# A change to a kernel

A Trainium2 kernel in raw Bass. Each change is traced through the code before it is run; then its result is given, and at the end why.

## The inputs

From the reference program:

~~~python
D_MODEL = 1024
BATCH = 1
SEQ = 512
DEPTH = 2
DEC_BATCH = 8
DEC_SEQ = 1
PAST_LEN = 512
PAGE_SIZE = 128
D_MIX = D_MODEL
ATTN_WIDTH = D_MIX // 2
CONV_CH = D_MIX - ATTN_WIDTH
HEAD_DIM = 64
N_HEADS = ATTN_WIDTH // (2 * HEAD_DIM)
N_SUB = 2 * N_HEADS
V_DIM = 2 * HEAD_DIM
ROT_DIM = HEAD_DIM // 4
ROPE_THETA = 500000.0
CONV_W = 31
CONV_BUF = CONV_W - 1
N_GROUPS = 4
EXP_PER_GROUP = 4
N_EXPERTS = N_GROUPS * EXP_PER_GROUP
TOP_K = 2
D_EXPERT = D_MODEL // 2
Q_BLOCK = 128
EPS = 1e-6
D_IN = 3 * ATTN_WIDTH + 2 * CONV_CH
kernel_name = 'hymba_diffattn_conformer_hiermoe_step'
_drawn_inputs = setup_inputs
def setup_inputs(seed: int = 0) -> dict:
    key = jax.random.key(seed)
    ks = jax.random.split(key, 32)
    f = jnp.float32
    n_pages = PAST_LEN // PAGE_SIZE
    n_phys = (DEC_BATCH * n_pages * 5) // 4
    nrm = lambda k, shape, s: jax.random.normal(k, shape, f) * s
    perm = jax.random.permutation(ks[5], n_phys)[:DEC_BATCH * n_pages]
    return {
        'x_prompt': nrm(ks[0], (BATCH, SEQ, D_MODEL), 1.0),
        'x_sample': nrm(ks[1], (DEC_BATCH, DEC_SEQ, D_MODEL), 1.0),
        'cache_k': nrm(ks[2], (DEPTH, n_phys, PAGE_SIZE, N_SUB, HEAD_DIM), 1.0),
        'cache_v': nrm(ks[3], (DEPTH, n_phys, PAGE_SIZE, N_HEADS, V_DIM), 1.0),
        'state_conv': nrm(ks[4], (DEPTH, DEC_BATCH, CONV_BUF, CONV_CH), 0.5),
        'page_table': perm.reshape(DEC_BATCH, n_pages).astype(jnp.int32),
        'norm1_g': 1.0 + nrm(ks[6], (DEPTH, D_MODEL), 0.02),
        'w_in': nrm(ks[7], (DEPTH, D_MODEL, D_IN), D_MODEL ** -0.5),
        'q_norm_g': 1.0 + nrm(ks[8], (DEPTH, HEAD_DIM), 0.02),
        'k_norm_g': 1.0 + nrm(ks[9], (DEPTH, HEAD_DIM), 0.02),
        'lam_q1': nrm(ks[10], (DEPTH, HEAD_DIM), 0.1),
        'lam_k1': nrm(ks[11], (DEPTH, HEAD_DIM), 0.1),
        'lam_q2': nrm(ks[12], (DEPTH, HEAD_DIM), 0.1),
        'lam_k2': nrm(ks[13], (DEPTH, HEAD_DIM), 0.1),
        'subln_g': 1.0 + nrm(ks[14], (DEPTH, V_DIM), 0.02),
        'conv_w': nrm(ks[15], (DEPTH, CONV_W, CONV_CH), CONV_W ** -0.5),
        'conv_b': nrm(ks[16], (DEPTH, CONV_CH), 0.02),
        'conv_ln_g': 1.0 + nrm(ks[17], (DEPTH, CONV_CH), 0.02),
        'conv_ln_b': nrm(ks[18], (DEPTH, CONV_CH), 0.02),
        'w_out': nrm(ks[19], (DEPTH, D_MIX, D_MODEL), D_MIX ** -0.5),
        'norm2_g': 1.0 + nrm(ks[20], (DEPTH, D_MODEL), 0.02),
        'w_router_group': nrm(ks[21], (DEPTH, D_MODEL, N_GROUPS), D_MODEL ** -0.5),
        'w_router_expert': nrm(ks[22], (DEPTH, D_MODEL, N_EXPERTS), D_MODEL ** -0.5),
        'w_gate': nrm(ks[23], (DEPTH, N_EXPERTS, D_MODEL, D_EXPERT), D_MODEL ** -0.5),
        'w_up': nrm(ks[24], (DEPTH, N_EXPERTS, D_MODEL, D_EXPERT), D_MODEL ** -0.5),
        'w_down': nrm(ks[25], (DEPTH, N_EXPERTS, D_EXPERT, D_MODEL), D_EXPERT ** -0.5),
    }
def setup_inputs(seed=0):
    import zlib
    import numpy as np
    out = dict(_drawn_inputs(seed))
    spreads = {}
    factors = {'subln_g': 15.433,
     'conv_ln_g': 7.567,
     'conv_ln_b': 16.23,
     'q_norm_g': 4.775,
     'lam_q1': 2.728,
     'lam_k1': 3.981,
     'norm2_g': 7.205}
    for name, (base, spread) in spreads.items():
        noise = np.random.default_rng([zlib.crc32(name.encode()), seed]).standard_normal(out[name].shape)
        drawn = base * np.exp(spread * noise) if base else spread * noise
        out[name] = __import__('jax').numpy.asarray(drawn.astype(out[name].dtype))
    for name, factor in factors.items():
        out[name] = (out[name] * factor).astype(out[name].dtype)
    return out
~~~

## The kernel

This version passes the check below. Parts that the changes do not touch are left out, as marked.

~~~python
import math
from contextlib import ExitStack
import numpy as np
import concourse.bass as bass
from concourse import mybir
ALU = mybir.AluOpType
ACT = mybir.ActivationFunctionType
AX = mybir.AxisListType.X
F32 = mybir.dt.float32
BF16 = mybir.dt.bfloat16
I32 = mybir.dt.int32
U32 = mybir.dt.uint32
P = 128
D = 1024
KC = D // P
SEQ, DEC = 512, 8
# ... lines 17 to 20 left out
HEADS, SUBS, HD, VD = 4, 8, 64, 128
AW = 512
PAGES = 4
N_PHYS = 40
PAST = PAGES * P
# ... lines 26 to 34 left out
SCALE = HD ** -0.5
# ... lines 36 to 73 left out
def const_layout():
    at, out = 0, {}
    for name, width in (("ident", P), ("before", P), ("ones", P), ("causal", P), ("iota", P),
                        ("cos", TILES * ROT), ("sin", TILES * ROT), ("own_seq", DEC * SUBS),
# ... lines 78 to 85 left out
def const_table():
# ... lines 87 to 106 left out
    b, h = np.arange(DEC), np.arange(SUBS)
    own = np.zeros((DEC, DEC, SUBS))
    own[b, b, :] = 1
    put("own_seq", own)
    put("row_seq", own.transpose(1, 2, 0).reshape(DEC * SUBS, DEC))
    pair = np.zeros((DEC, SUBS, DEC, HEADS))
# ... lines 113 to 115 left out
    put("pair", pair.reshape(DEC * SUBS, DEC * HEADS))
# ... lines 117 to 148 left out
def hybrid_step(nc, a, o, x_rows, xn_rows):
# ... lines 150 to 162 left out
    with ExitStack() as ctx:
# ... lines 164 to 169 left out
        ring = sb("ring", [P, SLOTS, KC * AW])
        w_last = sb("w_last", [P, KC * AW])
        v_rows = sb("v_rows", [P, TILES, AW])
        qk_t = sb("qk_t", [P, 2, HEADS, AW])
        u_t = sb("u_t", [P, CH, BUF + SEQ])
        conv = sb("conv", [P, CH, TOK])
        probs = sb("probs", [P, 4, AW])
# ... lines 177 to 182 left out
        pages = x[:, 0:4, :].rearrange("p t n -> p (t n)").rearrange("p (s n) -> p s n", n=AW)
        half4 = x[:, 4, :].rearrange("p (s n) -> p s n", n=AW)
        sig_rows = half4
        q_rep = half4
        att_t = half4
        qk_prod = w_last[:, :].rearrange("p (s g n) -> p s g n", s=2, g=PAGES)
# ... lines 189 to 199 left out
        s_dec = u_t[0:DEC * SUBS, 3, 0:PAST + 1]
# ... lines 201 to 212 left out
        lam_vec = qk_flat[:, 3072:3072 + 4 * HD].rearrange("p (s n) -> p s n", n=HD)
# ... lines 214 to 216 left out
        head_rows = sb("head_rows", [P, 2, HD])
# ... lines 218 to 223 left out
        sc_dec = sb("sc_dec", [P, PAGES, DEC * SUBS])
# ... lines 225 to 233 left out
        sn = sb("sn", [DEC, SUBS])
        sn_x = sb("sn_x", [DEC, DEC * SUBS])
        c_dec = u_t[0:DEC * SUBS, 2, BUF:BUF + 40]
        wide_flat = feat[:, 4:6, :].rearrange("p s n -> p (s n)")[:, 0:DEC * PAGES * DEC * HEADS]
        a_wide = wide_flat.rearrange("p (b g n) -> p b g n", b=DEC, g=PAGES)
# ... lines 239 to 261 left out
        pt = sb("pt", [1, DEC * PAGES], I32)
# ... lines 263 to 272 left out
        slots.append(feat[:, :, :].rearrange("p k n -> p (k n)")[:, 0:KC * AW])
# ... lines 274 to 276 left out
        page_in = [sem(f"page_in{s}") for s in range(8)]
        k_used = sem("k_used")
# ... lines 279 to 310 left out
        rep_ok = sem("rep_ok")
        prod_read = sem("prod_read")
# ... lines 313 to 404 left out
        def _(sp):
# ... lines 406 to 423 left out
            with sp.Fori(0, DEPTH) as l:
# ... lines 425 to 429 left out
                for s, u in enumerate((3, 4, 0, 1, 2)):
                    unit(w_in[bass.ds(l, 1), :, :, u * AW:(u + 1) * AW], s, 0, l)
                unit(w_out[bass.ds(l, 1), :, 0:4, :], 5, 0, l)
                def page(cache, s, i):
                    n = sp.value_load(pt[0:1, bass.ds(i, 1)], min_val=0, max_val=N_PHYS - 1)
                    sp.dma_start(pages[:, s, :], cache[bass.ds(l * N_PHYS + n, 1)].rearrange("a p n -> p (a n)"))\
                        .then_inc(page_in[s], 16)
# ... lines 437 to 440 left out
                with sp.Fori(1, 4) as g:
                    for half in range(2):
                        sp.wait_ge(k_used, l * 8 + g * 2 + (half - 1))
                        sp.sem_inc(tick, 1)
                        for j in range(4):
                            page(cache_k, half * 4 + j, g * 8 + (half * 4 + j))
                for half in range(2):
                    sp.wait_ge(k_used, l * 8 + 7 + half)
                    sp.sem_inc(tick, 1)
                    for j in range(4):
                        page(cache_v, half * 4 + j, half * 4 + j)
                sp.wait_ge(prod_read, l * 8 + 10)
# ... lines 453 to 455 left out
                with sp.Fori(1, 4) as g:
                    for half in range(2):
                        sp.wait_ge(v_used, l * 8 + g * 2 + (half - 1))
                        sp.sem_inc(tick, 1)
                        for j in range(4):
                            page(cache_v, half * 4 + j, g * 8 + (half * 4 + j))
# ... lines 462 to 491 left out
                with sp.If(n_spill > 0):
                    sp.wait_ge(dn_ps, l * UNITS + UNITS)
                    sp.sem_inc(tick, 1)
                    with sp.Fori(0, n_spill) as i:
# ... lines 496 to 510 left out
        def _(pe):
# ... lines 512 to 517 left out
            with pe.Fori(0, DEPTH) as l:
# ... lines 519 to 538 left out
                for c in range(CH):
                    if c >= 2:
                        pe.wait_ge(u_ok, l * CH + c - 1)
                    for half in range(2):
                        if c == 0:
                            pe.wait_ge(slot_in[half], l * 16 * loads_of(half) + 16)
                        main, smp = bank[2 * (c % 2) + half], bank[4 + c % 2][:, half * DEC:(half + 1) * DEC]
                        for k in range(KC):
                            w = ring[:, half, k * AW + c * P:k * AW + (c + 1) * P]
                            pe.matmul(main[:, :], w, feat[:, k, 0:SEQ], start=(k == 0), stop=(k == KC - 1))
                            mm = pe.matmul(smp, w, feat[:, k, SEQ:TOK], start=(k == 0), stop=(k == KC - 1))
                        if c == CH - 1:
                            mm.then_inc(slot_used[half], 1)
# ... lines 552 to 562 left out
                def qkv(i):
# ... lines 564 to 571 left out
                    for k in range(KC):
                        for j in range(3):
                            if i == 0 and k == 0:
                                pe.wait_ge(slot_in[2 + j], l * 16 * loads_of(2 + j) + 16)
                            mm = pe.matmul(dst[j][rows_at(t, j), :], feat[:, k, cols(t)],
                                           ring[:, 2 + j, k * AW:(k + 1) * AW], start=(k == 0), stop=(k == KC - 1))
                            if i == TILES - 1 and k == KC - 1:
                                mm.then_inc(slot_used[2 + j], 1)
                    if i == TILES - 1:
                        pe.wait_ge(rep_ok, l * DEC + 6)
# ... lines 582 to 591 left out
                def spread(b):
# ... lines 593 to 595 left out
                    else:
                        pe.wait_ge(rep_ok, l * DEC + b)
# ... lines 598 to 663 left out
                def sampled_scores():
                    pe.wait_ge(dec_in, l + 1)
                    pe.sem_inc(pe_tick, 1)
                    for g in range(PAGES):
                        turn(bank[5][0:DEC * SUBS, g * P:(g + 1) * P], sc_dec[:, g, :], P)
                    pe.matmul(bank[7][0:DEC * SUBS, 0:1], sn_x[:, :], ones[0:DEC, 0:1], start=True, stop=True)\
                        .then_inc(dec_s, 1)
                def sampled_weights():
                    pe.wait_ge(dec_c, l + 1)
                    for g in range(PAGES):
# ... lines 674 to 681 left out
                def sampled_values(b):
                    for j in range(PAGES):
                        slot = (b % 2) * PAGES + j
                        pe.wait_ge(page_in[slot], l * 128 + (b // 2) * 16 + 80)
                        mm = pe.matmul(bank[5][32 * j:32 * j + DEC * HEADS, :], a_wide[:, b, j, :], pages[:, slot, :],
                                       start=(b == 0 and j > 0), stop=(b == DEC - 1))
                    mm.then_inc(v_used, 1)
                pe.wait_ge(rep_ok, l * DEC + DEC)
# ... lines 690 to 740 left out
                def project(t, ks):
# ... lines 742 to 755 left out
                    for k in ks:
                        w = ring[:, 5, :] if k < 4 else w_last
                        for j in range(2):
                            mm = pe.matmul(bank[2 * (t % 2) + j][rows_at(t, j), :], feat[:, k, cols(t)],
                                           w[:, (k % 4) * D + j * AW:(k % 4) * D + (j + 1) * AW],
# ... lines 761 to 879 left out
                with pe.If(n_spill > 0):
                    pe.wait_ge(y_ok, l * 2 * UNITS + 2 * UNITS + 1)
                    pe.sem_inc(pe_tick, 1)
                    with pe.Fori(0, n_spill) as i:
# ... lines 884 to 914 left out
        def _(act):
# ... lines 916 to 918 left out
            with act.Fori(0, DEPTH) as l:
# ... lines 920 to 924 left out
                act.dma_start(head_rows[:, :, :].rearrange("p s n -> p (s n)"),
                              a["heads"][at_l, 0:2 * HD].to_broadcast([P, 2 * HD])).then_inc(params_in, 16)
                act.dma_start(lam_vec.rearrange("p s n -> p (s n)"),
                              a["heads"][at_l, 2 * HD:].to_broadcast([P, 4 * HD])).then_inc(params_in, 16)
# ... lines 929 to 942 left out
                for t in (0, 1, SAMPLE):
                    n = rows_of[t]
                    junk = feat[0:n, 2 * (t % 2):2 * (t % 2) + 2, 0:AW]
                    last = act.activation(junk, x[0:n, t, :].rearrange("p (s n) -> p s n", s=2), ACT.Square,
# ... lines 947 to 961 left out
                    act.activation(u_last, bank[5][0:BUF, :], ACT.Copy)
                    act.activation(u_new, bank[6][0:DEC, :], ACT.Copy).then_inc(ut_ok, 1)
                    act.wait_ge(ut_ok, l + 1)
                    act.dma_start(o["conv_prompt"][at_l].rearrange("a b w c -> (a b w) c"), u_last).then_inc(u_out, 16)
                    act.dma_start(o["conv_sample"][at_l].rearrange("a b w c -> (a b) w c")[:, BUF - 1, :], u_new)\
                        .then_inc(u_out, 16)
                    act.dma_start(o["conv_sample"][at_l].rearrange("a b w c -> (a b) w c")[:, 0:BUF - 1, :],
                                  a["state_conv"][at_l].rearrange("a b w c -> (a b) w c")[:, 1:BUF, :])\
                        .then_inc(u_out, 16)
                def squares(i):
                    t = order[i]
                    n = rows_of[t]
                    act.wait_ge(qkv_ps, l * TILES + i + 1)
                    if i >= 1:
                        act.wait_ge(qsq_read, l * TILES + i)
                    else:
                        act.wait_ge(st_ps, l + 1)
                    for j in range(2):
                        for h in range(SUBS):
                            act.activation(qk_sq[0:n, j, h * HD:(h + 1) * HD],
                                           bank[2 * (i % 2) + j][rows_at(t, j), h * HD:(h + 1) * HD], ACT.Square,
                                           accum_out=ss[0:n, SUBS * j + h:SUBS * j + h + 1])
                    act.drain()
                    root(rs[0:n, 0:16], ss[0:n, 0:16], 1.0 / HD, n).then_inc(qsq_ok, 1)
                    act.activation(v_rows[0:n, t, :], bank[4][rows_at(t, 2), :], ACT.Copy).then_inc(v_ok, 1)
                    act.wait_ge(v_ok, l * TILES + i + 1)
                    dst = v_sample[at_l] if t == SAMPLE else v_prompt[at_l][:, t]
                    act.dma_start(dst.rearrange("a p n -> (a p) n"), v_rows[0:n, t, :]).then_inc(v_out, 16)
                def keys_out(i):
                    t = order[i]
                    n = rows_of[t]
                    act.wait_ge(qk_ok, l * TILES + i + 1)
                    dst = k_sample[at_l] if t == SAMPLE else k_prompt[at_l][:, t]
                    act.dma_start(dst.rearrange("a p n -> (a p) n"), qk_rows[0:n, 1, :]).then_inc(k_out, 16)
                    if i >= 1:
                        act.wait_ge(qkt_ps, l * SAMPLE + i)
                        if i == 1:
                            act.wait_ge(u_out, l * 48 + 48)
                        for j in range(2):
                            last = act.activation(qk_t[:, j, :, cols(t)],
                                                  bank[5 + j][:, :].rearrange("p (h n) -> p h n", h=HEADS), ACT.Copy)
                        last.then_inc(qkt_ok, 1)
                def replicate(b):
                    act.wait_ge(rep_ps, l * DEC + b + 1)
                    if b >= 2:
                        act.wait_ge(k_used, l * DEC + b - 1)
                    act.activation(q_rep[:, b % 2, :], bank[7][:, :], ACT.Copy).then_inc(rep_ok, 1)
                squares(0)
                keys_out(0)
                squares(1)
                replicate(0)
                rows_of_u()
# ... lines 1014 to 1021 stand in the diff
                keys_out(TILES - 1)
                def exps(n):
                    qt, h = items[n]
                    width = (qt + 1) * P
                    act.wait_ge(max_ok, l * 16 + n + 1)
                    if n == 0:
                        act.wait_ge(k_out, l * 80 + 80)
                    if n >= 2:
                        act.wait_ge(at_ps, l * 16 + n - 1)
                    for j in range(2):
                        last = act.activation(probs[:, 2 * (n % 2) + j, 0:width], bank[2 * (n % 2) + j][:, 0:width],
                                              ACT.Exp, bias=mx[:, n % 2, j:j + 1], scale=SCALE,
                                              accum_out=zs[:, n % 2, j:j + 1])
                    last.then_inc(exp_ok, 1)
                def weights_out(n):
                    qt, h = items[n]
                    width = (qt + 1) * P
                    act.wait_ge(at_ps, l * 16 + n + 1)
                    if n == 0:
                        act.wait_ge(k_used, l * DEC + DEC)
                    if n >= 2:
                        act.wait_ge(pv_ps, l * 16 + n - 1)
                    act.activation(att_t[:, n % 2, 0:width], bank[4][:, 0:width], ACT.Copy).then_inc(at_ok, 1)
                def heads_out(qt):
                    act.wait_ge(ot_ps, l * SAMPLE + qt + 1)
                    act.activation(feat[:, 0:HEADS, cols(qt)], bank[7][:, :].rearrange("p (h n) -> p h n", h=HEADS),
                                   ACT.Copy, scale=vec[:, SUB + 1:SUB + 2]).then_inc(ot_ok, 1)
                exps(0)
                exps(1)
                for n in range(16):
                    weights_out(n)
                    if n + 2 < 16:
                        exps(n + 2)
                    if n == 6:
                        act.wait_ge(dec_m, l + 1)
                        act.activation(s_dec, s_dec, ACT.Exp, bias=small[0:DEC * SUBS, 9:10], scale=SCALE,
                                       accum_out=small[0:DEC * SUBS, 10:11]).then_inc(dec_e, 1)
                    if n % 4 == 2 and n > 4:
                        heads_out(n // 4 - 1)
                act.wait_ge(dec_o, l + 1)
                act.wait_ge(xc_ok, l * 2 + 2)
                for c in range(CH):
                    last = act.activation(feat[:, 4 + c, :], conv[:, c, :], ACT.Square)
                last.then_inc(csq_ok, 1)
                act.activation(o_wide, bank[5][:, :], ACT.Copy).then_inc(dec_w, 1)
                act.wait_ge(var_ps, l + 1)
                act.activation(rs_conv[:, 0:SEQ], bank[2][:, :], ACT.Sqrt, bias=cs("eps"), scale=1.0 / AW)
                act.activation(rs_conv[:, SEQ:TOK], bank[3][:, 0:DEC], ACT.Sqrt, bias=cs("eps"), scale=1.0 / AW)\
                    .then_inc(std_ok, 1)
                heads_out(SAMPLE - 1)
                act.wait_ge(cn_ok, l + 1)
                for c in range(CH):
                    last = act.activation(feat[:, 4 + c, :], conv[:, c, :], ACT.Silu, bias=vec[:, LB + c:LB + c + 1],
                                          scale=vec[:, LG + c:LG + c + 1])
                last.then_inc(cat_ok, 1)
                for t in range(TILES):
                    n = rows_of[t]
                    if t >= 1:
                        act.drain()
                    act.wait_ge(x2_ok, l * TILES + t + 1)
                    act.activation(qk_t[0:n, 0, 0:2, :], x[0:n, t, :].rearrange("p (s n) -> p s n", s=2), ACT.Square,
                                   accum_out=ss[0:n, t:t + 1])
                    act.drain()
                    root(rs[0:n, t:t + 1], ss[0:n, t:t + 1], 1.0 / D, n).then_inc(sq2_ok, 1)
                    act.dma_start(x_rows[t * P:t * P + n, :], x[0:n, t, :]).then_inc(rows_out, 16)
                    act.wait_ge(xn2_ok, l * TILES + t + 1)
                    act.dma_start(xn_rows[t * P:t * P + n, :], x[0:n, t, :]).then_inc(rows_out, 16)
                act.wait_ge(r_d, l * 2 + 1)
                act.activation(pick[:, 2, 0:TILES * GROUPS], pick[:, 1, 0:TILES * GROUPS], ACT.Exp).then_inc(r_e, 1)
                act.wait_ge(r_d, l * 2 + 2)
                act.activation(few[:, 7, :], few[:, 6, :], ACT.Exp).then_inc(r_e, 1)
                def silu(u):
                    act.wait_ge(gu_ps, l * UNITS + u + 1)
                    act.activation(hid[:, u % 2, :], bank[2 + 2 * (u % 2)][:, :], ACT.Silu).then_inc(silu_ok, 1)
                def hidden_out(u):
                    act.wait_ge(ht_ps, l * UNITS + u + 1)
                    act.activation(hid_t[:, u % 2, :, :], bank[6][:, :].rearrange("p (c n) -> p c n", c=FC), ACT.Copy)\
                        .then_inc(ht_ok, 1)
                def y_half(u):
                    act.wait_ge(dn_ps, l * UNITS + u + 1)
                    act.wait_ge(y_add, adds_before(l, max(u - 1, 0)))
                    act.activation(ye[:, u % 2, 0:F], bank[0][:, :], ACT.Copy, scale=gate[:, u:u + 1])\
                        .then_inc(y_ok, 1)
                act.wait_ge(idx_ok, l + 1)
                silu(0)
                for u in range(UNITS):
                    hidden_out(u)
                    if u + 1 < UNITS:
                        silu(u + 1)
                    y_half(u)
                act.wait_ge(spill_ok, l + 1)
                act.sem_inc(act_tick, 1)
                n_spill = act.value_load(sp_i[0:1, 0:1], min_val=0, max_val=MAX_SPILL)
                before = act.value_load(sp_i[0:1, 1:2], min_val=0, max_val=DEPTH * MAX_SPILL)
                with act.If(n_spill > 0):
                    with act.Fori(0, n_spill) as i:
                        m = act.snap(before + i)
                        act.wait_ge(sp_gu, m + 1)
                        act.activation(hid[:, 0, :], bank[2][:, :], ACT.Silu).then_inc(sp_silu, 1)
                        act.wait_ge(sp_ht, m + 1)
                        act.activation(hid_t[:, 0, :, :], bank[6][:, :].rearrange("p (c n) -> p c n", c=FC), ACT.Copy)\
                            .then_inc(sp_htok, 1)
                        act.wait_ge(sp_dn, m + 1)
                        act.activation(ye[:, 0, 0:F], bank[0][:, :], ACT.Copy, scale=gate[:, UNITS:UNITS + 1])\
                            .then_inc(sp_y, 1)
        @block.gpsimd
        def _(pool):
            pool.dma_start(x_rows[0:SEQ, :], a["x_prompt"].rearrange("b s d -> (b s) d")).then_inc(y_add, 16)
            pool.dma_start(x_rows[TOK:TOK + P, :], a["x_prompt"].rearrange("b s d -> (b s) d")[0:P, :])\
# ... lines 1131 to 1146 stand in the diff
                def gather(e):
                    b = e % 2
                    if e >= 2:
                        pool.wait_ge(xt_ps, l * 2 * UNITS + 2 * (e - 2) + 2)
                        pool.sem_inc(pool_tick, 1)
                    pool.indirect_dma_start(out=xe[:, b, :], out_offset=None, in_=xn_rows[:, :],
                                            in_offset=bass.IndirectOffsetOnAxis(ap=rows_g[:, e:e + 1], axis=0),
                                            bounds_check=TOK - 1, oob_is_err=False).then_inc(xe_in[b], 16)
                def add_rows(e):
                    b = e % 2
                    pool.wait_ge(y_ok, l * 2 * UNITS + 2 * e + 3)
                    for i, rows in enumerate(halves_of(e)):
                        pool.wait_ge(y_add, adds_before(l, e) + 16 * i)
                        pool.sem_inc(pool_tick, 1)
                        n, at = (P, UNITS + 1 + e) if i else (rows.stop, e)
                        pool.indirect_dma_start(out=x_rows[:, :],
                                                out_offset=bass.IndirectOffsetOnAxis(ap=rows_g[0:n, at:at + 1], axis=0),
                                                in_=ye[0:n, b, :], in_offset=None, compute_op=ALU.add)\
                            .then_inc(y_add, 16)
                gather(0)
                gather(1)
                gather(2)
                for e in range(UNITS):
                    if e + 3 < UNITS:
                        gather(e + 3)
                    add_rows(e)
                pool.wait_ge(y_add, adds_before(l, UNITS))
                pool.wait_ge(spill_ok, l + 1)
                pool.sem_inc(pool_tick, 1)
                n_spill = pool.value_load(sp_i[0:1, 0:1], min_val=0, max_val=MAX_SPILL)
                before = pool.value_load(sp_i[0:1, 1:2], min_val=0, max_val=DEPTH * MAX_SPILL)
                with pool.If(n_spill > 0):
                    with pool.Fori(0, n_spill) as i:
                        m = pool.snap(before + i)
                        pool.wait_ge(sp_rows, m + 1)
                        pool.sem_inc(pool_tick, 1)
                        pool.indirect_dma_start(
                            out=xe[:, 0, :], out_offset=None, in_=xn_rows[:, :],
                            in_offset=bass.IndirectOffsetOnAxis(ap=rows_g[:, UNITS:UNITS + 1], axis=0),
                            bounds_check=TOK - 1, oob_is_err=False).then_inc(sp_xe, 16)
                        pool.wait_ge(sp_y, m * 2 + 2)
                        pool.sem_inc(pool_tick, 1)
                        pool.indirect_dma_start(
                            out=x_rows[:, :],
                            out_offset=bass.IndirectOffsetOnAxis(ap=rows_g[:, UNITS:UNITS + 1], axis=0),
                            in_=ye[:, 0, :], in_offset=None, compute_op=ALU.add).then_inc(sp_add, 16)
                        pool.wait_ge(sp_add, m * 16 + 16)
                pool.sem_inc(params_go, 1)
                pool.sem_inc(layer_go, 1)
        @block.vector
        def _(v):
            def tt(out, in0, in1, op):
                return v.tensor_tensor(out, in0, in1, op)
# ... lines 1200 to 1215 left out
            v.sem_inc(prod_read, 2)
# ... lines 1217 to 1220 left out
            with v.Fori(0, DEPTH) as l:
                v.wait_ge(x_in, l * 32 + 32)
                for t in (2, 3):
                    v.tensor_tensor_reduce(out=feat[:, 2 * t:2 * t + 2, 0:AW],
# ... lines 1225 to 1238 left out
                v.tensor_tensor_reduce(out=qk_prod[:, 0, 0, 0:HD], in0=lam_vec[:, 0, :], in1=lam_vec[:, 1, :],
                                       scale=1.0, scalar=0.0, op0=ALU.mult, op1=ALU.add, accum_out=small[:, 0:1])
                v.tensor_tensor_reduce(out=qk_prod[:, 0, 1, 0:HD], in0=lam_vec[:, 2, :], in1=lam_vec[:, 3, :],
# ... lines 1242 to 1260 left out
                def convolve(c, first=0, last=(TAPS - 1) // TAPS_STEP):
# ... lines 1262 to 1267 left out
                    with v.Fori(first, last) as g:
                        for i in range(TAPS_STEP):
                            w = g * TAPS_STEP + (i + 1)
                            v.scalar_tensor_tensor(acc, u_t[:, c, bass.ds(w, SEQ)], conv_w[:, c, bass.ds(w, 1)], acc,
                                                   ALU.mult, ALU.add)
                            v.drain()
                def convolve_two(c, first, last):
                    v.drain()
                    if first == 0:
                        for k in (c, c + 1):
                            v.tensor_scalar(conv[:, k, 0:SEQ], u_t[:, k, 0:SEQ], conv_w[:, k, 0:1],
                                            vec[:, CB + k:CB + k + 1], ALU.mult, ALU.add)
                        v.drain()
                    with v.Fori(first, last) as g:
                        for i in range(PAIR_STEP):
                            w = g * PAIR_STEP + (i + 1)
                            for k in (c, c + 1):
                                v.scalar_tensor_tensor(conv[:, k, 0:SEQ], u_t[:, k, bass.ds(w, SEQ)],
                                                       conv_w[:, k, bass.ds(w, 1)], conv[:, k, 0:SEQ], ALU.mult, ALU.add)
                            v.drain()
                def rows_norm(i):
                    t = order[i]
                    n = rows_of[t]
                    v.wait_ge(qsq_ok, l * TILES + i + 1)
                    v.reciprocal(rs[0:n, 0:16], rs[0:n, 0:16])
                    v.drain()
                    if i >= 1:
                        v.wait_ge(k_out, l * 80 + 16 * i)
                    if i >= 2:
                        v.wait_ge(qkt_ps, l * SAMPLE + i - 1)
                    for j in range(2):
                        last = tt(qk_rows[0:n, j, :].rearrange("p (h d) -> p h d", d=HD),
                                  bank[2 * (i % 2) + j][rows_at(t, j), :].rearrange("p (h d) -> p h d", d=HD),
                                  rs[0:n, 8 * j:8 * j + 8].unsqueeze(2).to_broadcast([n, SUBS, HD]), ALU.mult)
                    last.then_inc(qk_free, 1)
                    v.drain()
                    for j in range(2):
                        q4 = qk_rows[0:n, j, :].rearrange("p (h d) -> p h d", d=HD)
                        tt(q4, q4, head_rows[0:n, j:j + 1, :].to_broadcast([n, SUBS, HD]), ALU.mult)
                    v.drain()
                    both = qk_rows[0:n, :, :].rearrange("p s (h d) -> p (s h) d", d=HD)
                    x1, x2 = both[:, :, 0:ROT], both[:, :, ROT:2 * ROT]
                    tab = [cs(name)[0:n, t * ROT:(t + 1) * ROT].unsqueeze(1).to_broadcast([n, 16, ROT])
                           for name in ("cos", "sin")]
                    r = [rope[0:n, j, :].rearrange("p (h d) -> p h d", d=ROT) for j in range(4)]
                    tt(r[0], x1, tab[0], ALU.mult)
                    tt(r[1], x2, tab[1], ALU.mult)
                    tt(r[2], x2, tab[0], ALU.mult)
                    tt(r[3], x1, tab[1], ALU.mult)
                    v.drain()
                    tt(x1, r[0], r[1], ALU.subtract)
                    tt(x2, r[2], r[3], ALU.add)
# ... lines 1320 to 1329 stand in the diff
                    .then_inc(st_ok, 1)
                glu(0)
                convolve(0)
                glu(1)
                glu(2)
                convolve(1, 0, 1)
                glu(3)
                convolve(1, 1)
                v.drain()
                v.wait_ge(st_ps, l + 1)
                for c in range(CH):
                    y = conv[:, c, SEQ:TOK]
                    v.tensor_scalar(y, u_smp[:, c, :], conv_w[:, c, BUF:TAPS], vec[:, CB + c:CB + c + 1],
                                    ALU.mult, ALU.add)
                    v.drain()
                    last = tt(y, y, bank[7][:, c * DEC:(c + 1) * DEC], ALU.add)
                last.then_inc(conv_ok, 1)
                rows_norm(0)
                v.tensor_copy(q_smp, qk_rows[0:DEC, 0, :]).then_inc(q_smp_ok, 1)
                tt(qk_new, qk_rows[0:DEC, 0, :], qk_rows[0:DEC, 1, :], ALU.mult)
                v.drain()
                v.tensor_reduce(sn[:, :], qk_new.rearrange("p (h d) -> p h d", d=HD), AX, ALU.add)
                v.drain()
                tt(sn_x[:, :].rearrange("p (b h) -> p b h", h=SUBS),
                   sn[:, :].unsqueeze(1).to_broadcast([DEC, DEC, SUBS]),
                   cs("own_seq", DEC).rearrange("p (b h) -> p b h", h=SUBS), ALU.mult)
                convolve_two(2, 0, 1)
                rows_norm(1)
                convolve_two(2, 1, 2)
                rows_norm(2)
                score_sums(0)
                score_sums(1)
                convolve_two(2, 2, 3)
                rows_norm(3)
                score_sums(2)
                score_sums(3)
                rows_norm(4)
                score_sums(4)
                score_sums(5)
                v.drain().then_inc(conv_ok, 1)
                def softmax_a(n):
                    qt, h = items[n]
                    width = (qt + 1) * P
                    v.wait_ge(s_ps, l * 16 + n + 1)
                    if n >= 2:
                        v.wait_ge(exp_ok, l * 16 + n - 1)
                    for j in range(2):
                        blk = bank[2 * (n % 2) + j][:, qt * P:width]
                        tt(blk, blk, cs("causal"), ALU.add)
                    v.drain()
                    for j in range(2):
                        v.tensor_reduce(mx[:, n % 2, 2 + j:3 + j], bank[2 * (n % 2) + j][:, 0:width], AX, ALU.max)
# ... lines 1382 to 1390 left out
                    v.tensor_scalar(tmp[:, 2:3], tmp[:, 1:2], zs[:, n % 2, 0:1], small[:, 4:5], ALU.mult, ALU.mult)
                    v.drain()
                    p0, p1 = probs[:, 2 * (n % 2), 0:width], probs[:, 2 * (n % 2) + 1, 0:width]
                    v.scalar_tensor_tensor(p0, p1, tmp[:, 2:3], p0, ALU.mult, ALU.add).then_inc(a_ok, 1)
                def finish_rows(qt):
                    o3 = o_rows.rearrange("p (h n) -> p h n", h=HEADS)
                    v.drain()
                    v.wait_ge(pv_ps, l * 16 + 4 * qt + 4)
                    if qt >= 1:
                        v.wait_ge(ot_ps, l * SAMPLE + qt)
                    tt(o3, bank[6][:, :].rearrange("p (h n) -> p h n", h=HEADS),
                       rz[:, qt % 2, :].unsqueeze(2).to_broadcast([P, HEADS, P]), ALU.mult).then_inc(o_ok, 1)
                    v.drain()
                    tt(o_sq, o_rows, o_rows, ALU.mult)
                    v.drain()
                    v.tensor_reduce(ss[:, 0:4], o_sq.rearrange("p (h n) -> p h n", h=HEADS), AX, ALU.add)
                    v.drain()
                    rsqrt(rs[:, 0:4], ss[:, 0:4], 4, 1.0 / VD)
                    tt(o3, o3, rs[:, 0:4].unsqueeze(2).to_broadcast([P, HEADS, P]), ALU.mult).then_inc(o_ok, 1)
                R = DEC * SUBS
                def centre():
                    v.wait_ge(mean_ps, l * 2 + 1)
                    v.scalar_tensor_tensor(conv[:, :, 0:SEQ], bank[7][:, :].unsqueeze(1).to_broadcast([P, CH, SEQ]),
                                           -1.0 / AW, conv[:, :, 0:SEQ], ALU.mult, ALU.add).then_inc(xc_ok, 1)
                def centre_sampled():
                    v.wait_ge(mean_ps, l * 2 + 2)
                    v.scalar_tensor_tensor(conv[:, :, SEQ:TOK],
                                           bank[7][:, 0:DEC].unsqueeze(1).to_broadcast([P, CH, DEC]),
                                           -1.0 / AW, conv[:, :, SEQ:TOK], ALU.mult, ALU.add).then_inc(xc_ok, 1)
                def sampled_max():
                    v.memset(wide_flat, 0.0)
                    v.wait_ge(dec_s, l + 1)
                    v.tensor_copy(s_dec[:, 0:PAST], bank[5][0:R, :])
                    v.tensor_copy(s_dec[:, PAST:PAST + 1], bank[7][0:R, 0:1])
                    v.drain()
                    v.tensor_reduce(small[0:R, 8:9], s_dec, AX, ALU.max)
                    v.drain()
                    v.tensor_scalar(small[0:R, 9:10], small[0:R, 8:9], -SCALE, None, ALU.mult).then_inc(dec_m, 1)
                def sampled_combine():
                    v.wait_ge(dec_e, l + 1)
                    v.reciprocal(small[0:R, 11:12], small[0:R, 10:11])
                    v.tensor_scalar(small[0:R, 12:13], cs("odd", R), small[0:R, 4:5], cs("even", R), ALU.mult, ALU.add)
                    v.drain()
                    tt(small[0:R, 13:14], small[0:R, 12:13], small[0:R, 11:12], ALU.mult)
                    v.tensor_scalar(c_dec[:, 32:40], cs("row_seq", R), s_dec[:, PAST:PAST + 1], None, ALU.mult)
                    v.drain()
                    v.tensor_scalar(c_dec[:, 0:32], cs("pair", R), small[0:R, 13:14], None, ALU.mult).then_inc(dec_c, 1)
                def sampled_weights_out():
                    v.wait_ge(dec_a, l + 1)
                    for b in range(DEC):
                        own = slice(b * HEADS, (b + 1) * HEADS)
                        v.tensor_copy(a_wide[:, b, :, own], bank[5][:, 0:P].rearrange("p (g n) -> p g n", g=PAGES)[:, :, own])
                    v.tensor_copy(a_new[:, :], bank[5][0:DEC, P:P + 32]).then_inc(dec_ok, 1)
                    v.memset(u_t[:, 3, 0:BUF], 0.0)
                v.wait_ge(ut_ps, l + 1)
                softmax_a(0)
                softmax_a(1)
                for n in range(16):
                    softmax_b(n)
                    if n + 2 < 16:
                        softmax_a(n + 2)
                    if n == 2:
                        score_sums(6)
                    if n == 3:
                        score_sums(7)
                        v.drain().then_inc(dec_in, 1)
                    if n == 6:
                        sampled_max()
                    if n == 7:
                        sampled_combine()
                    if n == 8:
                        sampled_weights_out()
                    if n == 12:
                        centre()
                    if n == 14:
                        centre_sampled()
                    if n % 4 == 0 and n >= 4:
                        finish_rows(n // 4 - 1)
                finish_rows(SAMPLE - 1)
                v.wait_ge(std_ok, l + 1)
                v.reciprocal(rs_conv, rs_conv)
                v.drain()
                tt(conv[:, :, :], conv[:, :, :], rs_conv.unsqueeze(1).to_broadcast([P, CH, TOK]), ALU.mult)\
                    .then_inc(cn_ok, 1)
                v.wait_ge(dec_t, l + 1)
                for h in range(HEADS):
                    v.tensor_copy(o_dec[:, 0, h * DEC:(h + 1) * DEC], bank[4][:, h * 32 + h:(h + 1) * 32:HEADS])
                v.drain()
                tt(o_dec[:, 1, :], o_dec[:, 0, :], o_dec[:, 0, :], ALU.mult).then_inc(dec_q, 1)
                v.wait_ge(dec_r, l + 1)
                rsqrt(o_dec[:, 2, :], bank[5][:, 0:32], 32, 1.0 / VD)
                tt(o_dec[:, 0, :], o_dec[:, 0, :], o_dec[:, 2, :], ALU.mult)
                v.drain()
                v.tensor_scalar(feat[:, 0:HEADS, SEQ:TOK], o_dec[:, 0, :].rearrange("p (h b) -> p h b", h=HEADS),
                                vec[:, SUB + 1:SUB + 2], None, ALU.mult).then_inc(dec_f, 1)
                v.wait_ge(x_again, l * 32 + 32)
                def turned(t):
                    n = rows_of[t]
                    for g in range(2):
                        v.wait_ge(turn2_ps, l * 10 + 2 * t + g + 1)
                        b = bank[4 + g][:, :].rearrange("p (c n) -> p c n", c=4)[:, :, 0:n]
                        tt(feat[:, 4 * g:4 * g + 4, cols(t)], b,
                           vec[:, G2 + 4 * g:G2 + 4 * g + 4].unsqueeze(2).to_broadcast([P, 4, n]), ALU.mult)\
                            .then_inc(feat2_ok, 1)
                for t in range(TILES):
                    n = rows_of[t]
                    v.wait_ge(wo_ps, l * TILES + t + 1)
                    for j in range(2):
                        xs = x[0:n, t, j * AW:(j + 1) * AW]
                        tt(xs, xs, bank[2 * (t % 2) + j][rows_at(t, j), :], ALU.add)
                    v.drain().then_inc(x2_ok, 1)
                    v.wait_ge(sq2_ok, l * TILES + t + 1)
                    v.reciprocal(rs[0:n, t:t + 1], rs[0:n, t:t + 1])
                    v.drain()
                    v.wait_ge(rows_out, l * 160 + 32 * t + 16)
                    v.tensor_scalar(x[0:n, t, :], x[0:n, t, :], rs[0:n, t:t + 1], None, ALU.mult).then_inc(xn2_ok, 1)
                    turned(t)
                    if t == 0:
                        v.memset(logit[:, SAMPLE, :], 0.0)
                        v.memset(chosen[:, TILES * EXPERTS:], 0.0)
# ... lines 1511 to 1521 left out
                def first_max(values, top, hit, scratch):
                    v.tensor_reduce(few[:, top, :], values, AX, ALU.max)
# ... lines 1524 to 1528 left out
                    v.tensor_reduce(few[:, 15, :], scratch, AX, ALU.min)
# ... lines 1530 to 1545 left out
                v.tensor_reduce(el, pick[:, 5, :].rearrange("p (t g j) -> p t j g", t=TILES, g=GROUPS), AX, ALU.add)
# ... lines 1547 to 1554 left out
                v.tensor_reduce(few[:, 3, :], grid(2), AX, ALU.add)
# ... lines 1556 to 1595 left out
                v.tensor_reduce(ranks[:, 1, :], rival, AX, ALU.add)
# ... lines 1597 to 1604 left out
                v.tensor_reduce(ranks[:, 3, :], rival, AX, ALU.add)
                v.tensor_reduce(few[:, 14, :], t16[4], AX, ALU.add)
# ... lines 1607 to 1612 left out
                v.tensor_reduce(key_s[:, :, :], moved, AX, ALU.add)
# ... lines 1614 to 1637 left out
                for u in range(UNITS):
                    if u >= 2:
                        v.wait_ge(idx_ps, l * UNITS + u - 1)
                    for q, rows in zip(places_of(u), halves_of(u)):
                        wide = [P, TILES, rows.stop - rows.start]
                        last = tt(hot[:, u % 2, :, rows], cs("iota")[:, rows].unsqueeze(1).to_broadcast(wide),
                                  key_s[:, :, q:q + 1].to_broadcast(wide), ALU.is_equal)
                    last.then_inc(hot_ok, 1)
# ... lines 1646 to 1690 left out
                for what, at in ((cs("expert_of"), 2), (cs("spill_j"), 10), (place_of[:, :], 20)):
                    tt(spill_b, spill_a, what.unsqueeze(1).to_broadcast([P, S, n_pairs]), ALU.mult)
                    v.drain()
                    v.tensor_reduce(sp_f[:, at:at + S], spill_b, AX, ALU.add)
# ... lines 1695 to 1704 left out
                with v.If(n_spill > 0):
                    with v.Fori(0, n_spill) as i:
# ... lines 1707 to 1731 left out
_OUTS = [("y_prompt", (1, SEQ, D)), ("y_sample", (DEC, 1, D)), ("k_prompt", (DEPTH, 1, SEQ, SUBS, HD)),
         ("v_prompt", (DEPTH, 1, SEQ, HEADS, VD)), ("conv_prompt", (DEPTH, 1, BUF, AW)),
         ("k_sample", (DEPTH, DEC, 1, SUBS, HD)), ("v_sample", (DEPTH, DEC, 1, HEADS, VD)),
         ("conv_sample", (DEPTH, DEC, BUF, AW))]
# ... lines 1736 to 1758 left out
~~~

## The check

Each version is built for the chip and then run in the instruction-level simulator with its race detector on. The run must end, and the outputs must be finite and agree with the reference within bounds. A version can fail by a data race, a semaphore race, a deadlock, NaN or inf, wrong values, a read of memory that it has not written, or a refusal by the build. The simulator fills memory that was never written with NaN and refuses most reads of bytes that still belong to an earlier tile.

## Change 1, to the kernel above

~~~diff
--- before.py
+++ after.py
@@ -1014,8 +1014,8 @@
                 replicate(1)
                 for i in range(2, TILES):
                     squares(i)
+                    keys_out(i - 1)
                     replicate(2 * i - 2)
-                    keys_out(i - 1)
                     if i < 4:
                         replicate(2 * i - 1)
                 replicate(7)
@@ -1131,16 +1131,6 @@
                 .then_inc(y_add, 16)
             pool.wait_ge(start_in, 48)
             with pool.Fori(0, DEPTH) as l:
-                with pool.Fori(0, 4) as g:
-                    for half in range(2):
-                        for j in range(4):
-                            pool.wait_ge(page_in[half * 4 + j], l * 128 + g * 16 + 16)
-                        pool.wait_ge(rep_ok, l * DEC + g * 2 + (half + 1))
-                        pool.wait_ge(prod_read, l * DEC + g * 2 + (half + 1))
-                        pool.tensor_tensor(
-                            qk_prod[:, half, :, :], pages[:, half * 4:half * 4 + 4, :],
-                            q_rep[:, half:half + 1, :].to_broadcast([P, PAGES, AW]), ALU.mult)\
-                            .then_inc(k_used, 1)
                 pool.wait_ge(rows_out, l * 160 + 160)
                 pool.wait_ge(idx_ok, l + 1)
                 pool.sem_inc(pool_tick, 1)
@@ -1320,10 +1310,15 @@
                     v.drain().then_inc(qk_ok, 1)
                     v.engine_nop().then_inc(qsq_read, 1)
                 def score_sums(b):
-                    v.wait_ge(k_used, l * DEC + b + 1)
-                    for g in range(PAGES):
-                        last = v.tensor_reduce(sc_dec[:, g, b * SUBS:(b + 1) * SUBS],
-                                               qk_prod[:, b % 2, g, :].rearrange("p (h d) -> p h d", d=HD), AX, ALU.add)
+                    half = b % 2
+                    for j in range(PAGES):
+                        v.wait_ge(page_in[half * PAGES + j], l * 128 + (b // 2) * 16 + 16)
+                    v.wait_ge(rep_ok, l * DEC + b + 1)
+                    tt(qk_prod[:, half, :, :], pages[:, half * PAGES:half * PAGES + PAGES, :],
+                       q_rep[:, half:half + 1, :].to_broadcast([P, PAGES, AW]), ALU.mult).then_inc(k_used, 1)
+                    v.drain()
+                    last = v.tensor_reduce(sc_dec[:, :, b * SUBS:(b + 1) * SUBS],
+                                           qk_prod[:, half, :, :].rearrange("p g (h d) -> p g h d", d=HD), AX, ALU.add)
                     last.then_inc(prod_read, 1)
                 v.wait_ge(params_in, l * 16 * N_PARAM_DMAS + 16 * N_PARAM_DMAS)
                 tt(state[:, :, :], state[:, :, :], state_w.unsqueeze(1).to_broadcast([4 * BUF, 2, AW]), ALU.mult)\
~~~

### Trace

1. The hunks, in order.
   - Act: `keys_out(i - 1)` moves ahead of `replicate(2 * i - 2)` for i = 2, 3, 4. This touches `qk_ok`, `qkt_ps`, `k_out`, `rep_ok`, `k_used`, banks 5 to 7, `qk_t` and `q_rep`.
   - Pool: the loop forming `qk_prod` from `pages` and `q_rep` goes. Its waits on `page_in`, `rep_ok` and `prod_read`, and its increment of `k_used`, go with it.
   - Vector: `score_sums(b)` drops its wait on `k_used`. It gains the waits on `page_in` and `rep_ok`, forms the product itself, increments `k_used`, drains, and reduces four pages in one instruction into `sc_dec`.

2. Act order after the move: squares(2), keys_out(1), replicate(2), replicate(3), squares(3), keys_out(2), replicate(4), replicate(5), squares(4), keys_out(3), replicate(6), replicate(7), keys_out(4). Does this still run against the vector order?
   - `replicate(2)` waits `k_used` >= l*8 + 1, which is now score_sums(0), behind rows_norm(2). rows_norm(2) waits `k_out` >= l*80 + 32, so it needs keys_out(0) and keys_out(1). Both precede replicate(2), so the move serves this case.
   - Middle trip: replicate(4) needs `k_used` 3, score_sums(2), behind rows_norm(3), which needs `k_out` 48 from keys_out(2). That is also earlier on act.
   - Last: replicate(6) needs `k_used` 5, score_sums(4), behind rows_norm(4), which needs `k_out` 64 from keys_out(3). That is earlier too.
   - The PE order of `spread` against the transposes that raise `qkt_ps` is in lines left out, so whether keys_out(i - 1) can meet its `qkt_ps` wait before replicate(2i - 2) is not decided here.

3. Is the new product legal and correctly shaped? `qk_prod[:, half, :, :]` is [128, 4, 512], `pages[:, 4 half : 4 half + 4, :]` is [128, 4, 512], and `q_rep` broadcasts [128, 1, 512] to it. All are SBUF views from partition 0, so the two tensor inputs share a start quadrant, the case the Trainium skill wants for one Vector instruction. The reduction reads [128, 4, 8, 64] along the last axis and writes [128, 4, 8], the same cells that four separate reductions filled. Nothing is off here.

4. Are the page waits right? For b = 0 the wait is l*128 + 16 on slots 0 to 3; for b = 3 it is l*128 + 32 on slots 4 to 7; for b = 7, l*128 + 64. Each slot takes four key pages and four value pages per layer, 8 * 16 = 128, and the value waits begin at +80. The counts agree with the removed pool waits with g = b // 2. The next load into a half on SP waits `k_used` l*8 + g*2 + half - 1: g = 1, half 0 needs 2*1 + 0 - 1 = 1, the product for b = 0. Product completion, not issue, raises it, so the load cannot overtake the read.

5. Could `qk_prod` be read before it is written, or overwritten early? Inside a call, `v.drain()` stands between the product and the reduction; the Trainium skill says back-to-back Vector instructions do not make a read-after-write safe by themselves. Product b writes half b % 2, last read by the reduction of b - 2. Between those lie either the drain of call b - 1 or rows_norm's drains on the same queue. For `q_rep`, replicate(b) waits `k_used` l*8 + b - 1, the product b - 2, which used the same half. Closed.

6. Who else waits on `k_used`? SP waits up to l*8 + 8 for the value pages, and `weights_out(0)` has `if n == 0: act.wait_ge(k_used, l * DEC + DEC)`, because `att_t` and `q_rep` are the same bytes. In the old version product b waited `prod_read` >= l*8 + b + 1, with 2 added at the start. Product 7 needed 8, that is 2 + 6 reductions, score_sums(0) to score_sums(5). Those are all issued before the softmax loop, so `k_used` could reach 8 with score_sums(6) and (7) not begun.

7. Now `k_used` reaches l*8 + 8 only when score_sums(7) runs. Where is it? In the vector loop: `if n == 2: score_sums(6)` and `if n == 3: score_sums(7)`, each after `softmax_b(n)` and `softmax_a(n + 2)`. Can the vector queue get there while act holds at weights_out(0)?
   - Act: exps(0), exps(1), then n = 0: weights_out(0), and only afterwards exps(2). With act held there, `exp_ok` stands at l*16 + 2.
   - Vector: softmax_a(0), softmax_a(1), n = 0: softmax_b(0), softmax_a(2) with wait `exp_ok` >= l*16 + 1, met. n = 1: softmax_b(1), softmax_a(3) with wait l*16 + 2, met. n = 2: softmax_b(2), then softmax_a(4), whose printed line is `v.wait_ge(exp_ok, l * 16 + n - 1)`, l*16 + 3.
   - That third increment is exps(2), behind weights_out(0) on the in-order act queue. score_sums(6) stands after softmax_a(4) on the vector queue, and score_sums(7) further on.

8. Does any other line raise `k_used` or `exp_ok`? The only printed `k_used` increment is now the product in score_sums. With calls 0 to 5 done, `k_used` is l*8 + 6 and act waits for l*8 + 8. `exp_ok` comes from exps alone. Even a perfectly favourable PE and all DMAs landed leave the circle: act weights_out(0) waits on score_sums(7), which queues behind softmax_a(4), which waits on exps(2), which queues behind weights_out(0). With l = 0: `k_used` 6 of 8, `exp_ok` 2 of 3. It fails in the first layer on every schedule.

9. The accesses before this point are ordered by steps 4 and 5. The unseen PE order of step 2 could only add another stall. The forecast is a deadlock between act and vector at the start of the attention loop of layer 0, no value having gone wrong before it.

Verdict before the run: it deadlocks (chance of passing: 3 in 100).

### Result

The version deadlocked.

~~~text
DeadlockException: Deadlock detected!
simulate(): machine quiescent with 13 timeline(s) still parked — deadlock:
  Core 0: DVE waits for ACT, ACT waits for DVE.
  The program has branches, so an instruction said to be still to come may never run.
  Core 0: DVE is stuck at I-5185 (Reciprocal, kernel.py:1383): exp_ok (Sem170) is 2 and must be >= 3. ACT I-3702 (Activation, kernel.py:1032) adds 1 on each pass of its loop, and ACT is stuck in that loop at I-3710; 15 more instructions would add to it.
  Core 0: ACT is stuck at I-3710 (Activation, kernel.py:1044): k_used (Sem133) is 6 and must be >= 8. DVE I-4983 (TensorTensor, kernel.py:1189) adds 1 on each pass of its loop, and DVE is stuck in that loop at I-5185; 7 more instructions would add to it.
  Core 0: SP is stuck at I-469 (EventSemaphore, just before kernel.py:434): k_used (Sem133) is 6 and must be >= 7. DVE I-4983 (TensorTensor, kernel.py:1189) adds 1 on each pass of its loop, and DVE is stuck in that loop at I-5185; 7 more instructions would add to it.
  Core 0: PL is stuck at I-4114 (RegisterAlu, just before kernel.py:1142): rows_out (Sem205) is 0 and must be >= 160. ACT I-38
~~~

## Trying a fix

Steps 6 to 8 found this circle. ACT's `k_used` 6 of 8 is `weights_out(0)`; DVE's Reciprocal at `exp_ok` 2 of 3 is `softmax_b(2)`, slightly ahead of the named `softmax_a(4)`. SP's 7 lacks the same products. Calls 6 and 7 must precede `softmax_b(2)`.

~~~diff
--- before.py
+++ after.py
@@ -1445,8 +1445,8 @@
                     if n + 2 < 16:
                         softmax_a(n + 2)
-                    if n == 2:
+                    if n == 1:
                         score_sums(6)
+                        score_sums(7)
                     if n == 3:
-                        score_sums(7)
                         v.drain().then_inc(dec_in, 1)
                     if n == 6:
~~~

The stall shows `softmax_a(3)` passed with act held at `weights_out(0)`. Both replicas precede that line, and SP, waiting for 7, has issued every key page, so calls 6 and 7 can run there and raise `k_used` to 8. Their waits, product halves and drains stay as they were; `dec_in` keeps its place. The remaining risk is a second fault, such as a race on `pages` or a bank in left-out lines, hidden behind the stall. Chance of passing: 88 in 100.

The patched version passed the check.

The run confirms that calls 6 and 7 can run after `softmax_a(3)`; the patched version was not run on a chip. It cures the circle. Two corrections: "SP's 7 lacks the same products" is false, since 7 needs only `score_sums(6)`, and placing the Reciprocal in `softmax_b(2)` guesses at left-out lines. The calls give up their later places behind `softmax_a(4)` and `softmax_a(5)`. Directly before the loop is another place that the calls could take.

## Why change 1 failed

The deciding rule comes from the code's waits and the Trainium skill, "PSUM — Partial Sum Buffer": ScalarE and VectorE queues are strict FIFO, so an increment placed behind a blocked wait cannot come. Before the change, Pool's product 7 needed `prod_read` 8, that is 2 plus six reductions, so Pool could finish all eight products without calls 6 and 7. A chip would hang too, since neither queue can pass its wait.

The trace in hindsight. Right cause, settled in steps 7 and 8. Step 7 is false in letting the vector queue reach "softmax_b(2), then softmax_a(4)": DVE stopped earlier, at a Reciprocal, likely inside `softmax_b(2)`. Step 7 passed `softmax_b` without noting that its opening lines are left out; the printed `softmax_a(4)` wait closes the same circle. Step 2's open doubt, the unseen PE order of `qkt_ps`, is settled in the simulator: that part ran through here and in the patched version. The trace named no second fault, and the patched version showed none.

To carry over. When a change moves a semaphore's increment from one engine's queue to another, recheck each wait on that semaphore against the new queue's program order, including the waits that the increment now stands behind.
